# A change to a kernel

A Trainium2 kernel in raw Bass. Each change is traced through the code before it is run; then its result is given, and at the end why.

## The inputs

From the reference program:

~~~python
D_MODEL = 1024
BATCH = 1
SEQ = 512
DEPTH = 1
HEAD_DIM = 64
A_HEADS = 6
A_BRANCHES = ((128, 1), (512, 4), (2048, 16))
B_HEADS = 4
B_KEY_DIM = 32
B_VAL_DIM = 64
B_GATE_RANK = 16
B_GATE_TAU = 16.0
B_CHUNK = 16
C_HEADS = 6
C_BLOCK = 256
C_TOPK = 3
C_QCHUNK = 16
REL_BUCKETS = 32
REL_MAX_DIST = 2048
D_FF = 4 * D_MODEL
EPS = 1e-6
NEG_INF = -1e30
A_WIDTH = A_HEADS * HEAD_DIM
B_QK = B_HEADS * B_KEY_DIM
B_WIDTH = B_HEADS * B_VAL_DIM
C_WIDTH = C_HEADS * HEAD_DIM
MIX_WIDTH = A_WIDTH + B_WIDTH + C_WIDTH
IN_SIZES = (A_WIDTH, A_WIDTH, A_WIDTH, B_QK, B_QK, B_WIDTH, B_WIDTH, B_GATE_RANK, C_WIDTH, C_WIDTH, C_WIDTH)
IN_WIDTH = sum(IN_SIZES)
DEPTH_2 = 2
GRID_W = 64
CTX_LEN = 256
MLA_HEADS = 8
QK_NOPE = 64
QK_ROPE = 32
V_HEAD = 64
Q_LORA = 384
KV_LORA = 256
AXIS_ROPE = QK_ROPE // 2
ROPE_BASE = 10000.0
Q_BLOCK = 128
FNET_GROUPS = 4
FNET_GROUP_W = 64
FNET_W = FNET_GROUPS * FNET_GROUP_W
HYENA_W = 256
HYENA_CONV = 3
FILTER_EMB = 33
FILTER_ORDER = 64
OFF_Q = 0
def setup_inputs(seed=0):
    out = dict(first_inputs(seed))
    for name, value in second_inputs(seed + 1).items():
        if name != "x":
            out[name + "_2"] = value
    return out
def setup_inputs(seed=0):
    import zlib
    import numpy as np
    out = dict(_drawn_inputs(seed))
    spreads = {}
    factors = {'norm1_w': 3.53,
     'gla_b_a': 3.81,
     'gla_norm_w': 8.0,
     'norm2_w': 3.112,
     'final_norm_w': 2.7,
     'ctx_2': 4.752,
     'norm1_g_2': 3.416,
     'q_norm_g_2': 8.0,
     'kv_norm_g_2': 8.0,
     'hy_conv_b_2': 8.0,
     'hy_b1_2': 7.602,
     'hy_freq_2': 8.0,
     'hy_b2_2': 5.654,
     'norm2_g_2': 4.334}
    for name, (base, spread) in spreads.items():
        noise = np.random.default_rng([zlib.crc32(name.encode()), seed]).standard_normal(out[name].shape)
        drawn = base * np.exp(spread * noise) if base else spread * noise
        out[name] = __import__('jax').numpy.asarray(drawn.astype(out[name].dtype))
    for name, factor in factors.items():
        out[name] = (out[name] * factor).astype(out[name].dtype)
    return out
~~~

## The kernel

This version passes the check below. Parts that the changes do not touch are left out, as marked.

~~~python
import math
from contextlib import ExitStack
import numpy as np
import concourse.bass as bass
from concourse import mybir
F32 = mybir.dt.float32
F32R = mybir.dt.float32r
ALU = mybir.AluOpType
ACT = mybir.ActivationFunctionType
AX = mybir.AxisListType
P = 128
D = 1024
KT = D // P
S = 512
SC = 256
T2 = S + SC
# ... lines 17 to 26 left out
NOPE, ROPE = 64, 32
QL, KVL = 384, 256
HY = 256
SLOT = 1024
RING = 5
SPLIT_RING = 4
AHEAD = 2
GROUP = 4
# ... lines 35 to 100 left out
        lo, hi = math.log(1e-2) / 1.5, math.log(1e-2) / 0.3
# ... lines 102 to 128 left out
class Lane:
    def __init__(self, sem):
        self.sem, self.count, self.queue, self.seen = sem, 0, [], {}
    def wait(self, *after):
        for mark in marks(after):
            sem, value = mark
            if self.seen.get(id(sem), 0) < value:
                self.seen[id(sem)] = value
                self.queue.append(lambda eng, sem=sem, value=value: eng.wait_ge(sem, value))
    def issue(self, instruction, *after, signal=True):
        self.wait(*after)
        if signal:
            self.count += 1
            self.queue.append(lambda eng: instruction(eng).then_inc(self.sem, 1))
        else:
            self.queue.append(instruction)
        return (self.sem, self.count)
    def dma(self, sem, total, instruction, *after):
        self.wait(*after)
        self.queue.append(lambda eng: instruction(eng).then_inc(sem, 16))
        return (sem, total)
    def now(self):
        return (self.sem, self.count) if self.count else None
    def run(self, eng):
        for instruction in self.queue:
# ... lines 154 to 162 left out
def build(nc, dr, out_t, at, order):
    plan = at
    with ExitStack() as top:
        def sem(name):
            return top.enter_context(nc.semaphore(name))
        pe, dve, act, pool, sp = (Lane(sem(n)) for n in ("pe_step", "dve_step", "act_step", "pool_step", "sp_step"))
        lanes = [pe, dve, act, pool]
        holes = [[nc.sbuf_base + 31 & ~31, nc.sbuf_usable_end & ~31, []]]
        def sb(scope, name, shape, dtype=F32, high=False):
            size = 4 * int(np.prod(shape[1:])) + 31 & ~31
            got = next((h for h in (holes[::-1] if high else holes) if h[1] - h[0] >= size), None)
            if got is None:
                raise MemoryError(f"{name} {size}: {[(h[0], h[1] - h[0]) for h in holes]}")
            at, since = got[1] - size if high else got[0], got[2]
            got[0 if not high else 1] += -size if high else size
            if got[0] == got[1]:
                holes.remove(got)
            for lane in lanes:
                lane.wait(since)
            scope.callback(give_back, at, size)
            return nc.alloc_sbuf_tensor_at(name, shape, dtype, offset=at)
        def give_back(at, size):
# ... lines 185 to 188 left out
            while i + 1 < len(holes):
                a, b = holes[i], holes[i + 1]
                if a[1] == b[0]:
# ... lines 192 to 195 left out
                    holes[i:i + 2] = [[a[0], b[1], list(latest.values())]]
                else:
                    i += 1
        def fence():
            all_now = [lane.now() for lane in lanes]
            for lane in lanes:
                lane.wait(all_now)
# ... lines 203 to 208 stand in the diff
        MOD = sb(top, "modulation", [P, 2, 2, 48])
        GS = sb(top, "gain_scale", [P, 2, 2, 2, KT])
        gain_12 = sb(top, "gain_of_both_norms", [P, KT])
        rs = sb(top, "row_stats", [P, 12])
        psum = top.enter_context(nc.psum_tensor("psum", [P, 8, 512], F32))
        def vec(name, i=0, rows=P):
            return vecs[0:rows, VEC[name][0] + i:VEC[name][0] + i + 1]
        ring_sem = [sem(f"ring_{i}") for i in range(RING)]
# ... lines 217 to 220 left out
        split_free = [None] * SPLIT_RING
        split_mark, split_of = {}, {}
        n_split, n_split_used = [0], [0]
        def queue_loads(upto):
            while queued[0] <= upto and queued[0] < len(used if order is None else order):
# ... lines 226 to 228 left out
                name, index, width, _ = (used if order is None else order)[i]
                src = dr[name][index] if width == SLOT else dr[name][index][:, 0:width]
                landed_at[i] = dma(sp, ring_sem[i % RING], 16 * (i // RING + 1), ring[:, i % RING, 0:width], src,
                                   ring_free.get(i - RING))
                queued[0] += 1
        def load(name, index, width=SLOT, split=False):
# ... lines 235 to 242 left out
        def split_ahead(upto):
            while n_split[0] <= upto and n_split[0] < len(used if order is None else order):
                i = n_split[0]
                name, index, width, split = order[i] if order is not None else used[i]
                if split:
# ... lines 248 to 254 left out
                    hi = act.issue(lambda eng, k=k, src=src, width=width: eng.copy(WS[:, k, 0, 0:width], src),
                                   landed_at[i], split_free[k])
                    lo = v_tt(WS[:, k, 1, 0:width], src, WS[:, k, 0, 0:width].bitcast(F32), ALU.subtract, hi, split_free[k],
# ... lines 258 to 260 left out
                    n_split_used[0] += 1
                n_split[0] += 1
        def load_split(name, index, width=SLOT):
            i, _ = load(name, index, width, True)
            split_ahead(i + AHEAD if order is not None else i)
# ... lines 266 to 274 stand in the diff
                next_bank["one" if n == 2 else "pair"] = (b + n) % 8 if n == 2 else (b // 2 + 1) % 4
            return b
        def bank(b, w=512, n=1):
            if n == 1:
                return psum[:, b, 0:w]
            return psum[:, b:b + 2, :].rearrange("p b w -> p (b w)")[:, 0:w]
        def mm(out, lhsT, rhs, start, stop, *after, signal=False):
            return pe.issue(lambda eng: eng.matmul(out, lhsT, rhs, start=start, stop=stop), *after, signal=signal)
        side = [0]
        def copy(out, in_, *after):
            side[0] += 1
            if side[0] % 2:
                return act.issue(lambda eng: eng.copy(out, in_), *after)
            return dve.issue(lambda eng: eng.tensor_copy(out, in_), *after)
        def v_tt(out, a, b, op, *after, lane=None):
            return (lane or dve).issue(lambda eng: eng.tensor_tensor(out, a, b, op), *after)
        def v_ts(out, a, s1, s2, op0, op1, *after, lane=None):
            if s2 is None:
                return (lane or dve).issue(lambda eng: eng.tensor_scalar(out, a, s1, None, op0), *after)
            return (lane or dve).issue(lambda eng: eng.tensor_scalar(out, a, s1, s2, op0, op1), *after)
        def v_stt(out, a, s, b, op0, op1, *after):
            return dve.issue(lambda eng: eng.scalar_tensor_tensor(out=out, in0=a, scalar=s, in1=b, op0=op0, op1=op1), *after)
        def fn(out, in_, f, *after, **kw):
            return act.issue(lambda eng: eng.activation(out, in_, f, **kw), *after)
# ... lines 299 to 302 left out
        def neg_rowmax(out, in_, *after):
            return dve.issue(lambda eng: eng.tensor_reduce(out, in_, AX.X, ALU.max, negate=True), *after)
        def turn(out, in_, *after, signal=True):
            return pe.issue(lambda eng: eng.transpose(out, in_, C["ident"][:, :]), *after, signal=signal)
        def copy_on(lane, out, in_, *after):
            if lane is act:
                return act.issue(lambda eng: eng.copy(out, in_), *after)
            return lane.issue(lambda eng: eng.tensor_copy(out, in_), *after)
        def scan(out, decay, add, *after):
            return dve.issue(lambda eng: eng.tensor_tensor_scan(out, decay, add, 0.0, ALU.mult, ALU.add), *after)
        def dot(scratch, a, b, out, *after):
            return dve.issue(lambda eng: eng.tensor_tensor_reduce(out=scratch, in0=a, in1=b, scale=1.0, scalar=0.0,
                                                                  op0=ALU.mult, op1=ALU.add, accum_out=out), *after)
        def dma(lane, sem_, total, dst, src, *after):
            return lane.dma(sem_, total, lambda eng: eng.dma_start(dst, src), *after)
        X1, XB = [(0, S)], [(0, S), (S, T2)]
        got = {name: [sem("inputs_" + name), 0] for name in ("first", "rest", "strips", "context")}
# ... lines 320 to 326 stand in the diff
        small = {}
        for name, rows, cols in (("rel_bias", REL_BUCKETS, A_HEADS + C_HEADS), ("w_a2", B_RANK, P),
                                 ("fw1", 33, 128), ("fw2", 64, 128), ("fw3", 64, 1024)):
            small[name] = sb(top, "s_" + name, [P, cols])
            fetch(small[name][0:rows, :], dr[name])
        for n in C:
            if n not in ("ident", "ones"):
                loaded = fetch(C[n][:, :], dr["c_" + n])
        for lane in lanes:
# ... lines 336 to 349 left out
        def column_sums(sums):
            b, c = take(1), 0
            for s_ in sums:
                nt = (s_.hi - s_.lo) // P
# ... lines 354 to 360 left out
        def on_all_partitions(out, values, diagonal, *after):
            nt = values.shape[1]
# ... lines 363 to 368 left out
        def inverse_narrow(sums, n):
            b, m, nt = column_sums([sums])
# ... lines 371 to 373 left out
        def inverse_spread(nt, m):
            b = take(2)
            return b, on_all_partitions(bank(b, nt * P, 2), rs[:, 0:nt], SQ[:, 1, 0:nt * P], m, bank_free[b], bank_free[b + 1])
        def inverse(sums, n):
            return inverse_spread(*inverse_narrow(sums, n))
        def all_squares(src, nt, ranges, ready):
            sums = SquareSum(ranges)
            for t in range(nt):
                sums.add(src(t), ready[t] if isinstance(ready, list) else ready)
            return sums
        def normed(spread, src, dst, nt, ranges, gain):
            b, ready = spread
            out = []
            for t in range(nt):
                ms = []
                for r, (a, z) in enumerate(ranges):
                    ms.append(v_stt(dst(t)[:, a:z], src(t)[:, a:z], gain(t, r), bank(b + r, z - a), ALU.mult, ALU.mult, ready))
                out.append(ms)
            bank_free[b] = bank_free[b + 1] = ms
# ... lines 393 to 416 stand in the diff
            out = []
            for t in range(KT):
                m = copy_on(act, HS[:, 0, t, lo:hi], MIX[:, t, lo:hi])
                out.append(v_tt(HS[:, 1, t, lo:hi], MIX[:, t, lo:hi], HS[:, 0, t, lo:hi].bitcast(F32), ALU.subtract, m,
                                lane=pool if t % 2 else dve))
            return out
        def products(b, ranges, w_hi, w_lo, x, k, n, ready, signal):
            for w, part in ((w_hi, 0), (w_hi, 1), (w_lo, 0)):
                for r, (lo, hi) in enumerate(ranges):
                    m = mm(psum[:, b + r, 0:hi - lo], w, x(part, k, lo, hi), k == 0 and w is w_hi and part == 0,
# ... lines 427 to 445 stand in the diff
                G = sb(scope, f"hidden_{layer}", [P, 2, 2 * GROUP, width], F32R)
                act_tmp = sb(scope, f"hidden_tmp_{layer}", [P, 2, width])
                g_ready, g_read, tmp_read = {}, [None] * (2 * GROUP), [None, None]
# ... lines 449 to 467 stand in the diff
                        for i in range(2):
                            b = take(2)
                            for j in range(GROUP):
                                f = g * GROUP + j
                                k = f % (2 * GROUP)
                                w = WS[:, slot, :, (i * GROUP + j) * P:(i * GROUP + j + 1) * P]
                                last = products(b, ranges, w[:, 0, :], w[:, 1, :], lambda part, _, a, z, k=k: G[:, part, k, a:z], j, GROUP,
                                                [ready, g_ready[f]], j == GROUP - 1)
                            ms = []
                            for r, (a, z) in enumerate(ranges):
                                x, ps = X[:, m + i, a:z], psum[:, b + r, 0:z - a]
# ... lines 479 to 483 left out
                            if g == NGROUP - 1:
                                sums.add(X[:, m + i, :], ms)
                                if gained is not None:
                                    gained[0].add(X[:, m + i, :], ms, gained[1](m + i))
                        split_free[slot] = last
                        next(work, None)
                        if m % 4 == 0:
                            next(work, None)
                    for j in range(GROUP):
# ... lines 493 to 499 stand in the diff
                for _ in work:
                    pass
            return sums
# ... lines 503 to 509 stand in the diff
            items = [(u, i) for u, unit in enumerate(units) for i in range(len(unit[1]))]
            info = [dict() for _ in items]
            pt_read = [None] * NPT
            pt_done = {}
            def logits(n):
                u, i = items[n]
                head, qs, k0 = units[u]
                q0, w = qs[i]
                if heads is not None:
# ... lines 519 to 528 left out
            def exps(n):
# ... lines 530 to 532 left out
                free = info[n - NP]["pt"] if n >= NP else None
                if strip_of is not None:
                    m = v_stt(Pb[:, j, 0:w], s, scale, strip_of(d["head"], d["q0"], w), ALU.mult, ALU.add, d["logits"], free,
                              strips[0][d["head"]])
                    if items[n][1] == 3:
                        strips[1][d["head"]] = m
                        if d["head"] + 2 < 6:
                            strips[2](d["head"] + 2)
                    bank_free[d["bank"]] = m
# ... lines 542 to 550 stand in the diff
            def diag(n):
                d = info[n]
                j = n % NP
                m = recip(st[:, j, 3:4], st[:, j, 1:2], d["exp"])
                d["prob"] = fn(Pb[:, j, 0:d["w"]], Pb[:, j, 0:d["w"]], ACT.Identity, m, scale=st[:, j, 3:4])
            def turn_p(n):
                u, i = items[n]
                d = info[n]
                j = n % NP
                nk = d["w"] // P
                col = d["q0"] - units[u][1][0][0]
                last = None
                for g in range(0, nk, 4):
                    b = take(1, "turn")
                    gn = min(4, nk - g)
                    for t in range(gn):
                        last = turn(psum[:, b, t * P:(t + 1) * P], Pb[:, j, (g + t) * P:(g + t + 1) * P],
                                    d["prob"], bank_free[b] if t == 0 else None, signal=t == gn - 1)
                    m = copy(PT[:, u % NPT, g:g + gn, col:col + P], psum[:, b, 0:gn * P].rearrange("p (t q) -> p t q", q=P),
                             last, pt_read[u % NPT] if i == 0 else None)
# ... lines 571 to 578 stand in the diff
                wq = P * len(qs)
                nk = max(w for _, w in qs) // P
                r0 = 64 * (head % 2)
                for t in range(nk):
                    first = next(i for i, (_, w) in enumerate(qs) if w > t * P) * P
                    m = mm(psum[r0:r0 + DH, b, first:wq], v_of(head, k0 // P + t), PT[:, u % NPT, t, first:wq],
# ... lines 585 to 590 stand in the diff
                if 0 <= n + AHEAD_E < len(items):
                    exps(n + AHEAD_E)
                if 0 <= n + 1 < len(items):
                    diag(n + 1)
# ... lines 595 to 600 stand in the diff
        mod_cond = sem("mod_cond")
        ready_mod = {}
        cond_of = lambda v: X[:, 4 * v:4 * v + 4, S:T2]
        mod_conditions = [0]
        mod_loads = [0]
        def modulation(scope, tag, tiles_of):
            junk = sb(scope, "mod_scratch" + tag, [P, 4, D // 4])
            mod_ring = sb(scope, "mod_ring" + tag, [P, 2, 4, D // 4])
# ... lines 609 to 623 left out
            first = mod_loads[0]
            def fetch_tile(i):
# ... lines 626 to 628 left out
                return dma(pool, mod_sem[k], 16 * ((first + i) // 2 + 1), mod_ring[:, k, :, :],
                           dr["w_mod"][l, t].rearrange("p (t c) -> p t c", t=4), read[k])
            landed = {0: fetch_tile(0)}
            for i, (l, t) in enumerate(tiles_of):
# ... lines 633 to 642 left out
                for v in range(2):
                    n = 48 if l == 0 or v == 0 else 16
                    m = v_tt(MOD[:, l, v, 0:n], MOD[:, l, v, 0:n], vecs[:, b0:b0 + n], ALU.add, m)
                    for w in range(2):
                        if l == 1 and v == 1 and w == 1:
                            continue
                        n0 = VEC[f"n{w + 1}_{l}"][0]
                        sc = 24 * w + 8
                        m = v_stt(GS[:, l, w, v, :], MOD[:, l, v, sc:sc + 8], 1.0, vecs[:, n0:n0 + 8], ALU.add, ALU.mult, m)
        block1 = ExitStack()
        V = sb(block1, "values", [P, S // P, D])
        B_ = sb(block1, "gla_in", [P, 5, S])
        qk = [ExitStack(), ExitStack()]
# ... lines 656 to 662 stand in the diff
            def f(ps, a, z, mark):
                m = copy(dst, ps, mark)
                proj.append(m)
                return m
            return f
        NH = A_HEADS + C_HEADS
        ROWS = nc.dram_tensor("bias_scratch", [NH, STRIP], F32, kind="Internal").ap()
        STRIPS = nc.dram_tensor("strip_scratch", [NH, P, S], F32, kind="Internal").ap()
        strip_saved = [None, None]
        def make_strips(scope):
            s_rows = sem("bias_rows_saved")
            s_raw = [sem("strip_raw_0"), sem("strip_raw_1")]
            s_saved = [sem("strip_saved_0"), sem("strip_saved_1")]
# ... lines 676 to 702 left out
            for h in range(NH):
# ... lines 704 to 707 left out
                b = take(1)
                flipped[k] = mm(bank(b), flip[:, :], raw[:, k, :], True, True, loaded_raw[h], bank_free[b], signal=True)
                m = copy(out[:, k, :], bank(b), flipped[k], strip_saved[k])
                bank_free[b] = m
                strip_saved[k] = dma(pool, s_saved[k], 16 * (h // 2 + 1), STRIPS[h], out[:, k, :], m)
        dsts = [QK[0][:, i, :] for i in range(6)] + [B_[:, i, :] for i in range(4)] + [QK[1][:, i, :] for i in range(6)]
        beside = ExitStack()
        strips_made = make_strips(beside)
# ... lines 716 to 728 stand in the diff
                slot, ready = load_split("w_v1", (half, s))
                for j in range(2):
                    k = 2 * s + j
                    for part, w in ((0, 0), (1, 0), (0, 1)):
                        for t in range(4):
                            m = mm(bank(bs[t]), HS[:, part, k, t * P:(t + 1) * P], WS[:, slot, w, j * 512:(j + 1) * 512],
                                   k == 0 and part + w == 0, k == KT - 1 and w == 1, ready,
                                   bank_free[bs[t]] if k == 0 and part + w == 0 else None, signal=(j == 1 and t == 3 and w == 1))
                split_free[slot] = m
# ... lines 738 to 744 left out
        for _ in strips_made:
            pass
        for _ in modulated:
            pass
        for lane in lanes:
# ... lines 750 to 755 left out
        s_strip = [sem("strip_load_0"), sem("strip_load_1")]
# ... lines 757 to 830 left out
        with ExitStack() as scope:
# ... lines 832 to 883 left out
            work = states()
            p_read, e_read, acc_done = [None, None], [None, None], [None, None]
            ready = {}
# ... lines 887 to 921 left out
            for pr in range(2):
                sq, inv = E_[:, pr, :], D1[:, pr, :]
# ... lines 924 to 928 left out
                m = v_ts(inv, bank(b), EPS, None, ALU.add, None, m, pool.now())
                bank_free[b] = m
                m = fn(inv, inv, ACT.Sqrt, m)
                m = recip(inv, inv, m)
                m = v_stt(inv, inv, vec("gla_norm", pr), ACC[:, pr, :], ALU.mult, ALU.mult, m)
                gla[f"out_{pr}"] = v_tt(H[:, 3 + pr, 0:S], (la, e1)[pr][:, :], inv, ALU.mult, gate_r[pr], m)
        front.close()
        block1.close()
        with ExitStack() as tail:
# ... lines 938 to 949 stand in the diff
            squares_2 = sb(tail, "squares_with_gain", [P, 2, S])
            sums_gained = SquareSum(X1, squares_2)
            context_sums = []
            def beside_mlp(scope):
                yield from modulation(scope, "_b", [(0, t) for t in range(MOD_FIRST, 48)] + [(1, t) for t in range(48)])
                act.wait(dve.now())
                landed = fetch(X[:, :, S:T2], dr["ctx_t"], "context")
                for _ in range(3):
                    yield
                context_sums.append(SquareSum([(S, T2)]))
                for t in range(KT):
# ... lines 961 to 967 stand in the diff
            m1 = inverse_root(rs[:, 0:4], m1)
            m2 = v_tt(rs[:, 4:8], psum[:, b, 4:8], rs[:, 0:4], ALU.mult, m1)
            m2 = v_tt(rs[:, 4:8], rs[:, 4:8], rs[:, 0:4], ALU.mult, m2)
            m2 = v_ts(rs[:, 4:8], rs[:, 4:8], 1.0 / D, EPS, ALU.mult, ALU.add, m2)
            m = v_ts(rs[:, 8:10], psum[:, b, 8:10], 1.0 / D, EPS, ALU.mult, ALU.add, m)
            bank_free[b] = m
            m = inverse_root(rs[:, 4:10], [m, m2])
            m = v_tt(rs[:, 4:8], rs[:, 4:8], rs[:, 0:4], ALU.mult, m)
            b = take(2)
# ... lines 977 to 982 left out
        filter_sem = [sem("filter_saved_0"), sem("filter_saved_1")]
        filter_saves = [0]
        s_filter = sem("filter_load")
        filter_loads = [0]
        def make_filters(scope, l, streams, norms):
# ... lines 988 to 992 left out
            for si, (lo, hi, nm) in enumerate(streams):
                L = hi - lo
                nt = L // P
# ... lines 996 to 1008 left out
                slot, landed = load("tables", plan["emb_" + nm][0], L)
# ... lines 1010 to 1021 left out
                for t0 in range(0, nt, 2):
                    slot, landed = load("tables", plan["decay_" + nm][0] + t0 // 2)
                    for t in (t0, t0 + 1):
# ... lines 1025 to 1034 left out
                        saved[j] = dma(pool, filter_sem[j], 16 * ((filter_saves[0] + 1) // 2), FILTERS[l][nm][:, t], both[:, j], u1, u2)
# ... lines 1036 to 1052 left out
        for l in range(2):
            last_layer = l == 1
            RG = X1 if last_layer else XB
# ... lines 1056 to 1058 left out
            LAT = sb(layer, f"latents_{l}", [P, 5, T2])
            KR = sb(layer, f"k_rope_{l}", [P, T2])
            norms = sb(layer, f"filter_norms_{l}", [P, 2, 2])
            tmp = SQ
# ... lines 1063 to 1066 left out
            HS = sb(norm_in, f"normed_in_{l}", [P, 2, KT, T2], F32R)
            filters_made = {}
            gain = (lambda t, r: gain_12[:, t:t + 1] if r == 0 else GS[:, 0, 0, 1, t:t + 1]) if l == 0 else (
                lambda t, r: GS[:, 1, 0, r, t:t + 1])
            spread = (both_spread[0], [both_spread[1], final_ready, gain_both]) if l == 0 else inverse(sums, D)
            h_ready = normed_split(spread, HS, XB, gain, lambda t, r: MOD[:, l, r, t:t + 1])
            proj = []
            def keep2(dst):
                def f(ps, a, z, mark):
                    m = copy(dst[:, a:z], ps, mark)
                    proj.append(m)
                    return m
# ... lines 1079 to 1084 left out
            def kr_out(ps, a, z, mark):
                if a == 0:
                    m, m1 = rotated(KR[64:96, a:z], ps, a, [mark, h_ready])
                    proj.append(m)
                    return m
                m = copy(KR[64:96, a:z], ps[64:96], mark)
                proj.append(m)
                return m
            x_of = lambda part, k, a, z: HS[:, part, k, a:z]
            beside = ExitStack()
            filters = make_filters(beside, l, streams, norms)
            next(filters)
# ... lines 1097 to 1106 stand in the diff
                    next(filters, None)
            for _ in filters:
                pass
            for lane in lanes:
                lane.wait(proj, list(filters_made.values()))
# ... lines 1112 to 1114 left out
            H = sb(mix2, f"mix_2_{l}", [P, KT, T2], high=True)
# ... lines 1116 to 1118 left out
            def short_conv(i):
                m = fn(U[:, i, 0:hi_all], HU[:, i, 0:hi_all], ACT.Identity, bias=vecs[:, cb + i:cb + i + 1],
                       scale=vecs[:, cw + 6 + i:cw + 7 + i])
# ... lines 1122 to 1129 left out
                z_ready[i] = v_tt(Z(i)[:, 0:hi_all], Z(i)[:, 0:hi_all], U[:, 4 + i, 0:hi_all], ALU.mult, m)
            lat_q = lambda t: LAT[:, t, :]
            lat_kv = lambda t: LAT[:, 3 + t, :]
            narrow = [None]
            made_norm = {}
# ... lines 1135 to 1141 stand in the diff
                made_norm["kv"] = normed(inverse_spread(*narrow[0]), lat_kv, lat_kv, 2, XB, lambda t, r: vec(f"kvn_{l}", t))
            def to_narrow(n):
                def f():
                    narrow[0] = inverse_narrow(narrow[0], n)
                return f
            conv = lambda i: lambda: short_conv(i)
            z_of = lambda i: lambda: make_z(i)
            with ExitStack() as scope:
                A_ = sb(scope, f"fourier_mid_{l}", [P, T2 // P, 512])
# ... lines 1151 to 1158 left out
                def over_tokens(lo, hi, nm, works):
                    b = take(2)
                    i0, n_rows, wid = plan["fourier_" + nm]
                    L = hi - lo
                    nt = L // P
                    for t in range(nt):
                        slot, landed = load("tables", i0 + t, wid)
# ... lines 1166 to 1194 left out
            def make_values(ts):
                slot, landed = load("w_uv", l)
# ... lines 1197 to 1204 left out
            with ExitStack() as one:
# ... lines 1206 to 1257 left out
                def back(si, lo, hi, nm, y_done):
                    L = hi - lo
# ... lines 1260 to 1283 left out
                else:
# ... lines 1285 to 1287 left out
                    y_done, _ = multiply_spectra(*streams[1])
# ... lines 1289 to 1291 left out
            with ExitStack() as scope:
# ... lines 1293 to 1295 left out
                def make_pair(p):
# ... lines 1297 to 1299 left out
                    slot, landed = load("w_uq", (l, p), 2 * 3 * P)
                    for h in heads:
                        free = logits_done.get(h - 3)
# ... lines 1303 to 1317 left out
                    slot, landed = load("w_uk", (l, p), 2 * P)
# ... lines 1319 to 1332 left out
                units = []
                for h in range(MH):
                    units.append((h, [(P * i, T2) for i in range(4)], 0))
                    if not last_layer:
                        units.append((h, [(S + P * i, SC) for i in range(2)], S))
                making = [iter(())]
                def feed(h, first):
                    if first and h % 2 == 0:
                        for _ in making[0]:
                            pass
# ... lines 1343 to 1349 stand in the diff
                          heads=(feed, made, logits_done))
            layer.close()
            def gate(comp):
                return lambda m, a: MOD[:, l, 0 if a == 0 else 1, comp * 8 + m:comp * 8 + m + 1]
            with ExitStack() as tail:
                HS = sb(tail, f"mix_split_2_{l}", [P, 2, KT, T2], F32R)
# ... lines 1356 to 1373 stand in the diff
        for t in range(KT):
            m = dma(sp, stored, 16 * (t + 1), out_t[:, t, :], X[:, t, 0:S], done[t])
        sp.wait(m)
        if order is None:
            return used
        with nc.Block() as block:
            @block.tensor
            def _(eng):
                pe.run(eng)
            @block.vector
            def _(eng):
                dve.run(eng)
            @block.scalar
            def _(eng):
                act.run(eng)
            @block.gpsimd
            def _(eng):
                pool.run(eng)
            @block.sync
            def _(eng):
# ... lines 1394 to 1396 left out
def lay_out(a):
# ... lines 1398 to 1403 left out
    AQ, AK, AV, BQ, BK, BV, BR, BA, CQ, CK, CV, _ = np.cumsum([0, 384, 384, 384, 128, 128, 256, 256, 16, 384, 384, 384])
# ... lines 1405 to 1407 left out
    d["w_in1"] = np.stack([tiles(w, slice(s, s + P)) for s in starts] + [slots_of(ba)])
    wv = np.concatenate([w[:, AV:AV + 384], w[:, BV:BV + 256], w[:, CV:CV + 384]], 1)
    d["w_v1"] = np.ascontiguousarray(wv.reshape(4, 2, P, 2, 512).transpose(3, 0, 2, 1, 4).reshape(2, 4, P, 1024))
    d["w_out1"] = np.stack([tiles(a["w_out"][0], c) for c in cols(KT)])
    def ff2(w):
        return np.ascontiguousarray(w.reshape(NGROUP, GROUP, P, KT // 2, 2, P).transpose(0, 3, 2, 4, 1, 5).reshape(NGROUP, KT // 2, P, SLOT))
    d["w_ff1"] = np.stack([tiles(a["w_ff1"][0], c) for c in cols(FT)])
# ... lines 1415 to 1419 left out
    st = [P * i for i in range(5)] + [off_f + P * i for i in range(8)]
    pad = np.zeros((D, 64), np.float32)
    kr = [slots_of(np.concatenate([pad, w2[l][:, off_kr + j], w2[l][:, off_kr + swap]], 1)) for l in range(2)]
    d["w_in2"] = np.stack([np.stack([tiles(w2[l], slice(s, s + P)) for s in st] + [kr[l]]) for l in range(2)])
# ... lines 1424 to 1432 left out
    d["w_out2"] = np.stack([np.stack([tiles(a["w_out_2"][l], c) for c in cols(KT)]) for l in range(2)])
    d["w_mlp1"] = np.stack([np.stack([tiles(a["w_mlp1_2"][l], c) for c in cols(FT)]) for l in range(2)])
# ... lines 1435 to 1460 left out
def kernel(**inputs):
# ... lines 1462 to 1464 left out
    def blank():
        nc = bacc.Bacc("TRN2", target_bir_lowering=False, num_devices=1)
        dr = {n: nc.dram_tensor("in_" + n, a.shape, F32, kind="ExternalInput").ap() for n, a in arrays.items()}
        return nc, dr, nc.dram_tensor("out_t", (P, KT, S), F32, kind="ExternalOutput").ap()
    order = build(*blank(), at, None)
    nc, dr, out_t = blank()
# ... lines 1471 to 1474 left out
~~~

## The check

Each version is built for the chip and then run in the instruction-level simulator with its race detector on. The run must end, and the outputs must be finite and agree with the reference within bounds. A version can fail by a data race, a semaphore race, a deadlock, NaN or inf, wrong values, a read of memory that it has not written, or a refusal by the build. The simulator fills memory that was never written with NaN and refuses most reads of bytes that still belong to an earlier tile.

## Change 1, to the kernel above

~~~diff
--- before.py
+++ after.py
@@ -203,6 +203,7 @@
         ring = sb(top, "weight_ring", [P, RING, SLOT])
         WS = sb(top, "weight_split", [P, SPLIT_RING, 2, SLOT], F32R)
         SQ = sb(top, "squares", [P, 2, T2])
+        SQF = sb(top, "shifted", [P, T2])
         X = sb(top, "residual", [P, KT, T2])
         C = {n: sb(top, "c_" + n, [P, CONST_W[n]]) for n in CONSTS if n not in ("bucket_of", "log_reach", "flip")}
         vecs = sb(top, "vecs", [P, VECS])
@@ -266,9 +267,9 @@
             return split_of[i], split_mark[i]
         bank_free = [None] * 8
         next_bank = {"pair": 0, "one": 0, "turn": 0}
-        PAIRS, ONES, TURN = [0, 2, 4, 6], [0, 1, 2, 3, 4, 5, 6, 7], [6, 7]
+        PAIRS, ONES, TURN = [0, 2, 4, 6], [0, 1, 2, 3, 4, 5, 6, 7], [4, 5, 6, 7]
         def take(n=1, pool_=None):
-            kind, banks = (pool_, {"turn": TURN, "logits": [0, 2, 4], "row": [0, 1, 2, 3, 4, 5]}[pool_]) if pool_ else ("pair", PAIRS) if n == 2 else ("one", ONES)
+            kind, banks = (pool_, {"turn": TURN, "logits": [0, 2], "row": [0, 1, 2, 3]}[pool_]) if pool_ else ("pair", PAIRS) if n == 2 else ("one", ONES)
             b = banks[next_bank.get(kind, 0) % len(banks)]
             next_bank[kind] = next_bank.get(kind, 0) + 1
             if pool_ is None:
@@ -320,7 +321,8 @@
         def fetch(dst, src, group="rest"):
             got[group][1] += 16
             return dma(act, got[group][0], got[group][1], dst, src)
-        fetch(X[:, :, 0:S], dr["x_t"], "first")
+        x_sem = [sem(f"x_{i}") for i in range(4)]
+        x_landed = [dma(sp, x_sem[i], 16, X[:, 2 * i:2 * i + 2, 0:S], dr["x_t"][:, 2 * i:2 * i + 2, :]) for i in range(4)]
         for n in ("ident", "ones"):
             fetch(C[n][:, :], dr["c_" + n], "first")
         first_loaded = fetch(vecs[:, :], dr["vecs"], "first")
@@ -393,24 +395,37 @@
             return out
         def normed_split(spread, HS, ranges, gain, shift=None):
             b, ready = spread
-            out = []
+            out, tmp_made, split = [], {}, {}
             last = [None, None]
+            full = SQF[:, :]
+            full_read = None
+            def scaled(t):
+                tmp_made[t] = [v_stt(SQ[:, t % 2, a:z], X[:, t, a:z], gain(t, r), bank(b + r, z - a), ALU.mult, ALU.mult, ready, last[t % 2])
+                               for r, (a, z) in enumerate(ranges)]
+            scaled(0)
             for t in range(KT):
-                ms, tm = [], []
+                if t + 1 < KT:
+                    scaled(t + 1)
+                ms = []
                 for r, (a, z) in enumerate(ranges):
-                    m = v_stt(SQ[:, t % 2, a:z], X[:, t, a:z], gain(t, r), bank(b + r, z - a), ALU.mult, ALU.mult, ready, last[t % 2])
-                    tm.append(m)
+                    m = tmp_made[t][r]
                     tmp, hi, lo = SQ[:, t % 2, a:z], HS[:, 0, t, a:z], HS[:, 1, t, a:z]
                     if shift is None:
-                        m = act.issue(lambda eng, hi=hi, tmp=tmp: eng.copy(hi, tmp), m)
-                        m = v_tt(lo, tmp, hi.bitcast(F32), ALU.subtract, m, lane=pool)
+                        m = copy_on(act, hi, tmp, m)
+                        m = v_tt(lo, tmp, hi.bitcast(F32), ALU.subtract, m, lane=pool if t % 2 else dve)
+                    elif t % 2:
+                        h = fn(hi, tmp, ACT.Identity, m, bias=shift(t, r), scale=1.0)
+                        m = fn(full[:, a:z], tmp, ACT.Identity, m, full_read, bias=shift(t, r), scale=1.0)
+                        m = v_tt(lo, full[:, a:z], hi.bitcast(F32), ALU.subtract, m, h, lane=pool)
                     else:
                         m = fn(hi, tmp, ACT.Identity, m, bias=shift(t, r), scale=1.0)
                         m = v_stt(lo, tmp, shift(t, r), hi.bitcast(F32), ALU.add, ALU.subtract, m)
                     ms.append(m)
                 last[t % 2] = ms
+                if t % 2:
+                    full_read = ms
                 out.append(ms)
-            bank_free[b] = bank_free[b + 1] = tm
+            bank_free[b] = bank_free[b + 1] = tmp_made[KT - 1]
             return out
         def split_mix(HS, MIX, ranges):
             lo, hi = ranges[0][0], ranges[-1][1]
@@ -427,19 +442,17 @@
                            k == n - 1 and w is w_lo, ready, bank_free[b + r] if k == 0 and w is w_hi and part == 0 else None,
                            signal=signal and w is w_lo and r == len(ranges) - 1)
             return m
-        def product(chunks, x, x_ready, ranges, take_out):
-            b = take(2)
-            total = sum(c[2] for c in chunks)
-            k = 0
-            for name, index, nk in chunks:
-                slot, ready = load_split(name, index, nk * P)
-                for j in range(nk):
-                    last = products(b, ranges, WS[:, slot, 0, j * P:(j + 1) * P], WS[:, slot, 1, j * P:(j + 1) * P], x, k, total,
-                                    [ready, x_ready[k] if isinstance(x_ready, list) else x_ready], j == nk - 1)
-                    k += 1
-                split_free[slot] = last
-            for r, (lo, hi) in enumerate(ranges):
-                bank_free[b + r] = take_out(psum[:, b + r, 0:hi - lo], lo, hi, last)
+        def product(weights, x, x_ready, ranges, take_outs):
+            bs = [take(2) for _ in weights]
+            slots = [load_split(*w) for w in weights]
+            for k in range(KT):
+                for i, (b, (slot, ready)) in enumerate(zip(bs, slots)):
+                    last = products(b, ranges, WS[:, slot, 0, k * P:(k + 1) * P], WS[:, slot, 1, k * P:(k + 1) * P], x, k, KT,
+                                    [ready, x_ready[k] if isinstance(x_ready, list) else x_ready], k == KT - 1)
+                    if k == KT - 1:
+                        split_free[slot] = last
+                        for r, (lo, hi) in enumerate(ranges):
+                            bank_free[b + r] = take_outs[i](psum[:, b + r, 0:hi - lo], lo, hi, last)
         def mlp(layer, w1, w2, HS, ranges, x_ready, gate, work, gained=None):
             with ExitStack() as scope:
                 width = ranges[-1][1]
@@ -449,19 +462,22 @@
                 sums = SquareSum(ranges)
                 x_of = lambda part, k, a, z: HS[:, part, k, a:z]
                 lo, hi = ranges[0][0], ranges[-1][1]
-                def up(f):
-                    k, j = f % (2 * GROUP), f % 2
-                    ms = []
-                    def relu(ps, a, z, mark):
-                        r = act_tmp[:, j, a:z]
-                        got_it = fn(r, ps, ACT.Relu, mark, tmp_read[j])
-                        h = fn(G[:, 0, k, a:z], r, ACT.Square, got_it, g_read[k])
-                        sq = v_tt(r, r, r, ALU.mult, h, lane=pool)
-                        ms.append(v_tt(G[:, 1, k, a:z], r, G[:, 0, k, a:z].bitcast(F32), ALU.subtract, sq, g_read[k]))
-                        return got_it
-                    product([w1(f)], x_of, x_ready, ranges, relu)
-                    g_ready[f] = tmp_read[j] = ms
-                    next(work, None)
+                def up(*fs):
+                    def relu_of(f):
+                        k, j = f % (2 * GROUP), f % 2
+                        before, ms = tmp_read[j], []
+                        g_ready[f] = tmp_read[j] = ms
+                        def relu(ps, a, z, mark):
+                            r = act_tmp[:, j, a:z]
+                            got_it = fn(r, ps, ACT.Relu, mark, before)
+                            h = fn(G[:, 0, k, a:z], r, ACT.Square, got_it, g_read[k])
+                            sq = v_tt(r, r, r, ALU.mult, h, lane=pool)
+                            ms.append(v_tt(G[:, 1, k, a:z], r, G[:, 0, k, a:z].bitcast(F32), ALU.subtract, sq, g_read[k]))
+                            return got_it
+                        return relu
+                    product([w1(f) for f in fs], x_of, x_ready, ranges, [relu_of(f) for f in fs])
+                    for _ in fs:
+                        next(work, None)
                 def down(g):
                     for m in range(0, KT, 2):
                         slot, ready = load_split(*w2(g, m // 2))
@@ -493,7 +509,9 @@
                         g_read[(g * GROUP + j) % (2 * GROUP)] = last
                 for g in range(NGROUP + 1):
                     if g < NGROUP:
-                        for j in range(GROUP):
+                        if g == 0:
+                            up(0, 1)
+                        for j in range(2 if g == 0 else 0, GROUP):
                             up(g * GROUP + j)
                     if g > 0:
                         down(g - 1)
@@ -503,7 +521,7 @@
         def attention(scope, tag, units, scale, q_of, k_of, v_of, strip_of, put, kmax, work=iter(()), strips=None, heads=None):
             one = kmax <= 512
             AHEAD_L, AHEAD_E = (5, 3) if one else (3, 2)
-            NP, NPT = AHEAD_E + 1, 1 if one else 2
+            NP, NPT = AHEAD_E + 1, 2
             Pb = sb(scope, tag + "_prob", [P, NP, kmax])
             PT = sb(scope, tag + "_probT", [P, NPT, kmax // P, S])
             st = sb(scope, tag + "_stat", [P, NP, 4])
@@ -542,9 +560,8 @@
                     m = neg_rowmax(st[:, j, 0:1], Pb[:, j, 0:w], m)
                     m = fn(Pb[:, j, 0:w], Pb[:, j, 0:w], ACT.Exp, m, bias=st[:, j, 0:1], scale=1.0, accum_out=st[:, j, 1:2])
                 else:
-                    m = neg_rowmax(st[:, j, 2:3], s, d["logits"], free)
-                    m = v_ts(st[:, j, 0:1], st[:, j, 2:3], scale, None, ALU.mult, None, m)
-                    m = fn(Pb[:, j, 0:w], s, ACT.Exp, m, free, bias=st[:, j, 0:1], scale=scale, accum_out=st[:, j, 1:2])
+                    m = neg_rowmax(st[:, j, 0:1], s, d["logits"], free)
+                    m = fn(Pb[:, j, 0:w], s, ACT.Exp, m, free, bias=st[:, j, 0:1], scale=1.0, accum_out=st[:, j, 1:2])
                     for r in range(d["nb"]):
                         bank_free[d["bank"] + r] = m
                 d["exp"] = m
@@ -571,8 +588,11 @@
                     bank_free[b] = m
                     pt_done.setdefault(u, []).append(m)
                 d["pt"] = last
+                if waiting[0] is not None:
+                    values(waiting[0])
+                    waiting[0] = None
                 if i == len(units[u][1]) - 1:
-                    values(u)
+                    waiting[0] = u
             def values(u):
                 head, qs, k0 = units[u]
                 b = take(1, "turn")
@@ -585,6 +605,7 @@
                            t == 0, t == nk - 1, pt_done[u], bank_free[b] if t == 0 else None, signal=t == nk - 1)
                 pt_read[u % NPT] = m
                 bank_free[b] = put(head, psum[r0:r0 + DH, b, 0:wq], qs[0][0], qs[0][0] + wq, m)
+            waiting = [None]
             for n in range(-AHEAD_L, len(items)):
                 if 0 <= n + AHEAD_L < len(items):
                     logits(n + AHEAD_L)
@@ -595,6 +616,7 @@
                 if n >= 0:
                     turn_p(n)
                 next(work, None)
+            values(waiting[0])
             for _ in work:
                 pass
         mod_sem = [sem("mod_ring_0"), sem("mod_ring_1")]
@@ -656,7 +678,7 @@
         QK = [sb(qk[1 - g], f"q_and_k_{1 - g}", [P, 6, S]) for g in range(2)][::-1]
         HS_1 = ExitStack()
         HS = sb(HS_1, "normed_1", [P, 2, KT, S], F32R)
-        h_ready = normed_split(inverse(all_squares(lambda t: X[:, t, :], KT, X1, None), D), HS, X1, lambda t, r: vec("norm1", t))
+        h_ready = normed_split(inverse(all_squares(lambda t: X[:, t, :], KT, X1, [x_landed[t // 2] for t in range(KT)]), D), HS, X1, lambda t, r: vec("norm1", t))
         x_of = lambda part, k, a, z: HS[:, part, k, a:z]
         proj = []
         def keep(dst):
@@ -716,13 +738,15 @@
         modulated = modulation(beside, "_a", [(0, t) for t in range(MOD_FIRST)])
         next(strips_made)
         next(modulated)
-        for i, dst in enumerate(dsts):
-            product([("w_in1", i, KT)], x_of, h_ready, X1, keep(dst))
-            next(strips_made, None)
+        dsts.append(B_[:, 4, :])
+        product([("w_in1", 0), ("w_in1", 1)], x_of, h_ready, X1, [keep(dsts[0]), keep(dsts[1])])
+        for i in range(2, len(dsts)):
+            product([("w_in1", i)], x_of, h_ready, X1, [keep(dsts[i])])
             next(modulated, None)
+            if i > 2:
+                next(strips_made, None)
             if i > 3:
                 next(modulated, None)
-        product([("w_in1", 16, KT)], x_of, h_ready, X1, keep(B_[:, 4, :]))
         for half in range(2):
             bs = [take(1) for _ in range(4)]
             for s in range(4):
@@ -938,12 +962,15 @@
             HS = sb(tail, "mix_split_1", [P, 2, KT, S], F32R)
             ready = split_mix(HS, H, X1)
             sums = SquareSum(X1)
-            for m_ in range(KT):
-                def add_x(ps, a, z, mark, m_=m_):
+            def add_x(m_):
+                def f(ps, a, z, mark):
                     done = v_tt(X[:, m_, a:z], ps, X[:, m_, a:z], ALU.add, mark)
                     sums.add(X[:, m_, :], done)
                     return done
-                product([("w_out1", m_, KT)], lambda part, k, a, z: HS[:, part, k, a:z], ready, X1, add_x)
+                return f
+            x_of = lambda part, k, a, z: HS[:, part, k, a:z]
+            for ms in [(0, 1)] + [(i,) for i in range(2, KT)]:
+                product([("w_out1", i) for i in ms], x_of, ready, X1, [add_x(i) for i in ms])
             fence()
             mix1.close()
             h_ready = normed_split(inverse(sums, D), HS, X1, lambda t, r: vec("norm2", t))
@@ -961,7 +988,7 @@
                     context_sums[0].add(X[:, t, :], landed)
                     yield
             with ExitStack() as scope:
-                sums = mlp("1", lambda f: ("w_ff1", f, KT), lambda g, m: ("w_ff2", (g, m)), HS, X1, h_ready, None,
+                sums = mlp("1", lambda f: ("w_ff1", f), lambda g, m: ("w_ff2", (g, m)), HS, X1, h_ready, None,
                            beside_mlp(scope), (sums_gained, lambda t: vec("final1", t)))
             b, m, _ = column_sums([sums, sums_gained, context_sums[0]])
             m1 = v_ts(rs[:, 0:4], psum[:, b, 0:4], 1.0 / D, EPS, ALU.mult, ALU.add, m)
@@ -1097,10 +1124,12 @@
             tiles_in = [(i, RG, keep2(LAT[:, i, :])) for i in range(3)] + [(i, XB, keep2(LAT[:, i, :])) for i in range(3, 5)]
             tiles_in += [(13, XB, kr_out)] + [(7 + i, RG, keep2(HU[:, i, :])) for i in range(6)]
             tiles_in += [(5 + i, RG, keep2(FU[:, i, :])) for i in range(2)]
-            for n, (i, rg, out) in enumerate(tiles_in):
-                product([("w_in2", (l, i), KT)], x_of, h_ready, rg, out)
-                if l == 0 and n < 2:
-                    for t in range(4 * n, 4 * n + 4):
+            together = tiles_in[:2]
+            product([("w_in2", (l, i)) for i, _, _ in together], x_of, h_ready, RG, [out for _, _, out in together])
+            for n, (i, rg, out) in enumerate(tiles_in[2:]):
+                product([("w_in2", (l, i))], x_of, h_ready, rg, [out])
+                if l == 0 and n == 0:
+                    for t in range(KT):
                         m = v_stt(X[:, t, 0:S], X[:, t, 0:S], vec("final1", t), bank(final_bank), ALU.mult, ALU.mult, final_ready)
                     bank_free[final_bank] = m
                 else:
@@ -1135,7 +1164,9 @@
             def q_squares():
                 narrow[0] = all_squares(lat_q, 3, RG, None)
             def q_norm():
-                made_norm["q"] = normed(inverse_spread(*narrow[0]), lat_q, lat_q, 3, RG, lambda t, r: vec(f"qn_{l}", t))
+                nt, m = narrow[0]
+                m = v_ts(rs[:, 0:nt], rs[:, 0:nt], 1.0 / math.sqrt(NOPE + ROPE), None, ALU.mult, None, m)
+                made_norm["q"] = normed(inverse_spread(nt, m), lat_q, lat_q, 3, RG, lambda t, r: vec(f"qn_{l}", t))
             def kv_squares():
                 narrow[0] = all_squares(lat_kv, 2, XB, None)
             def kv_norm():
@@ -1343,7 +1374,7 @@
                     if first and h % 2 and h + 1 < MH:
                         making[0] = make_pair((h + 1) // 2)
                     next(making[0], None)
-                attention(scope, f"mla{l}", units, 1.0 / math.sqrt(NOPE + ROPE),
+                attention(scope, f"mla{l}", units, None,
                           lambda h, a, z: QH[0:96, h % 3, a:z], lambda h, a, z: KH[0:96, h % 3, a:z],
                           lambda h, t: VH[:, t, h * DH:(h + 1) * DH], None,
                           lambda h, ps, a, z, mark: copy(H[64 * (h % 2):64 * (h % 2) + 64, h // 2, a:z], ps, mark), T2,
@@ -1356,18 +1387,20 @@
                 ready = split_mix(HS, H, RG)
                 sums = SquareSum(RG)
                 x_of = lambda part, k, a, z: HS[:, part, k, a:z]
-                for m_ in range(KT):
+                def add_x(m_):
                     ms = []
-                    def add_x(ps, a, z, mark, m_=m_, ms=ms):
+                    def f(ps, a, z, mark):
                         ms.append(v_stt(X[:, m_, a:z], ps, gate(2)(m_, a), X[:, m_, a:z], ALU.mult, ALU.add, mark))
                         if z == RG[-1][1]:
                             sums.add(X[:, m_, :], ms)
                         return ms[-1]
-                    product([("w_out2", (l, m_), KT)], x_of, ready, RG, add_x)
+                    return f
+                for ms in [(0, 1)] + [(i,) for i in range(2, KT)]:
+                    product([("w_out2", (l, i)) for i in ms], x_of, ready, RG, [add_x(i) for i in ms])
                 fence()
                 mix2.close()
                 h_ready = normed_split(inverse(sums, D), HS, RG, lambda t, r: GS[:, l, 1, r, t:t + 1], lambda t, r: MOD[:, l, r, 24 + t:25 + t])
-                sums = mlp(f"2_{l}", lambda f: ("w_mlp1", (l, f), KT), lambda g, m: ("w_mlp2", (l, g, m)), HS, RG, h_ready, gate(5), iter(()))
+                sums = mlp(f"2_{l}", lambda f: ("w_mlp1", (l, f)), lambda g, m: ("w_mlp2", (l, g, m)), HS, RG, h_ready, gate(5), iter(()))
             fence()
         done = normed(inverse(sums, D), lambda t: X[:, t, :], lambda t: X[:, t, :], KT, X1, lambda t, r: vec("final2", t))
         stored = sem("stored")
~~~

### Trace

1. Hunks in order.
 - `SQF` [P, T2] F32: 3072 bytes per partition in the top scope.
 - `TURN` becomes [4,5,6,7], "logits" [0,2], "row" [0..3].
 - X arrives by four SP DMAs on `x_0..x_3`, no longer through group "first".
 - `normed_split`: `scaled(t + 1)` runs ahead; odd tiles take new act/pool paths through SQF.
 - `product` takes a list of weights and interleaves them over k.
 - `mlp`: `up(*fs)`, with `up(0, 1)` first.
 - `attention`: NPT 2 always, no scale step in the non-strip branch, `values` deferred by one item.
 - Call sites of `product`: w_in1, w_out1, w_in2, w_out2. `final1` scaling moves.
 - `q_norm` scales `rs` by 1/sqrt(96); the attention scale becomes None.

2. X loading. Each DMA writes `X[:, 2*i:2*i+2, 0:S]` from `dr["x_t"][:, 2*i:2*i+2, :]`, both [P,2,512], on its own semaphore, raised by 16 once. i=0 covers tiles 0,1 and i=3 covers 6,7. The squares wait on `x_landed[t // 2]`: t=0→0, t=5→2, t=7→3, and `all_squares` indexes a list. Does `scaled` read X unguarded? Its `ready` comes from a matmul over sums of all the squares, so all four landings precede it. Group "first" counts itself in `fetch`, so `first_loaded` becomes 48 and matches its three DMAs. The columns S:T2 are other bytes.

3. `normed_split`, SQ slots. `scaled(0)` writes SQ[0]. At t=0 `scaled(1)` writes SQ[1], which held the diagonal for `inverse_spread`; `ready` marks the matmuls that read it. At t=1 `scaled(2)` writes SQ[0] and waits on `last[0]`, set at the end of t=0. At t=6 `scaled(7)` waits on `last[1]` from t=5. At t=7 nothing further is issued. Do the `last` marks cover every reader? With shift, on odd t, `h` and `full` read tmp on act, and the pool subtraction waits `m, h`, so its mark covers both. On even t the closing `v_stt` waits the activation. Without shift the subtraction waits the copy.

4. SQF. Act writes `full[:, a:z]` before pool reads it (`m`). At t=3 act waits `full_read`, the pool marks of t=1. At the start of a later call `full_read` is None. The previous call's t=7 pool read is in `h_ready[7]`, which PE waits before its k=7 products, and act later reads PSUM behind PE marks and behind `fence()`. No unordered rewrite shows. Operands are SBUF for pool, legal under the Trainium skill's GPSIMD page; act takes a [P,1] bias. Two activations of the same tmp give the fp32 value and its rounded part, so hi+lo is right.
 `bank_free` gets `tmp_made[KT - 1]`. All bank readers are dve steps, each issued in order with an increment, so the last count covers the earlier ones.

5. `product` with two weights. With indices i, i+1: the first `load_split` splits up to i+2, the second up to i+3. Where all of them are split, these are four items in four WS slots. The split of i+3 then reuses the slot of the split before i, whose `split_free` was set by a finished product. Where i+4 is split too, the next single product splits it into the slot of i, freed at k=7. For `w_in1`, `w_out1` and `w_out2` the ring issues loads and splits in the same relative order as before, so there `ring_free` of five earlier is recorded no later relative to its successor.
 PSUM: first trip takes pairs such as 0,1 and 2,3; starts at k=0 hit different banks, so zero regions stay apart. At k=7, i=0 the take-out reads the first pair while PE writes the second: separate banks. The signal sits on the last matmul, and the Trainium skill's PSUM page has matmuls complete in program order, so the mark covers both ranges.

6. Held `final_bank`. Before, two pairs were taken before its reads ended; now the pair product takes two and tile 2 a third before `bank_free[final_bank] = m`. Can the third pair hold it? The printed `b = take(2)` takes pair p. If `final_bank` is a following `take(1)`, it lies in pair p+1 and "pair" moves on to p+2. The three takes are p+2, p+3 and p; p is the spread's pair, freed by `normed_split`. The fourth take would meet p+1, but that comes after the scaling. This closes if nothing else takes a bank between; lines 977-982 and the first step of `filters` are left out.

7. `mlp.up`. For fs=(0,1): j=0,1, k=0,1, `before` None for both. `relu_of` registers the list `ms` before it fills, but `down` reads `g_ready` only after the product. At f=2, `before` is the full list of f=0. The range gives 2,3 for g=0 and 0..3 later: each f once. The w_in1 loop: 0,1 then 2..16, with 17 dsts after the append; w_out and w_in2 likewise cover each index once.

8. Attention banks. For "row": at logits(n+5) exps have been issued up to n+2, so three are live in four banks. First trips: logits 0,1,2, exps 0, logits 3, exps 1, then logits 4 takes bank 0, already released. For "logits": at logits(n+3) exps reach n+1, so two are live in banks 0 and 2; logits 2 takes bank 0 after exps(0). Exactly enough. Does other work draw from "logits"? `make_pair`'s takes are left out; one such take would alias a live item. Nothing printed shows it.

9. Deferred `values`. Unit u's last item sets `waiting`; `values(u)` follows the first transposes of u+1, which fill PT[(u+1)%2]. Unit u+2's copies wait `pt_read[u % 2]`, already set. Copies with i>0 skip that wait, possibly on the other engine, but their `last` is a later PE count than `values(u)`, so it covers it. The final `values(waiting[0])` closes the last unit before the scope ends.

10. Softmax. `neg_rowmax` writes st[:, j, 0:1] = -max; the exponential uses scale 1.0. Waiting `free` (transposes of n-4 or n-3, after their exp) covers the old reader. The scale comes in `q_norm`: `inverse_spread(nt, m)` fixes the tuple's order, and q up-projection and rotation are linear, so logits are scaled once. The strip branch keeps `scale`; MLA has `strip_of` None.

11. Space: SQF adds 3072 bytes everywhere, the 512-wide PT another 8192. The total cannot be formed, since constants and several scopes are left out.

12. Weighing. No fault is certain. Remaining risks are the unseen bank takes beside attention and around `final_bank`, then space. The riskiest new access is logits reuse of banks 0 and 2, closed by `bank_free[d["bank"] + r] = m` in exps, issued one item before the reuse. The forecast is that the version passes.

Verdict before the run: it passes the check (chance of passing: 75 in 100).

### Result

The version passed the check.

## Why change 1 passed

A near version failed with a data race:

~~~text
PsumBankConflict: PSUM bank conflict (core 0): Activation READ(psum) and the earlier DVE READ(psum) both use PSUM bank 6, partitions 0-31, and nothing orders them: the earlier instruction is DVE instruction #934 and engine Activation is only synchronized with DVE instructions through #929.
[cut]
~~~

From that version to this one:

~~~diff
--- before.py
+++ after.py
@@ -1129,6 +1129,6 @@
             for n, (i, rg, out) in enumerate(tiles_in[2:]):
                 product([("w_in2", (l, i))], x_of, h_ready, rg, [out])
-                if l == 0 and n < 2:
-                    for t in range(4 * n, 4 * n + 4):
+                if l == 0 and n == 0:
+                    for t in range(KT):
                         m = v_stt(X[:, t, 0:S], X[:, t, 0:S], vec("final1", t), bank(final_bank), ALU.mult, ALU.mult, final_ready)
                     bank_free[final_bank] = m
~~~

The easiest place to break is the bank that `final_bank` names, read by the `final1` scaling of X while products of layer 0 keep taking pairs. The first `product` call now takes two pairs, and the product at n == 0 takes a third, so three are taken before the first scaling step. Pairs rotate over [0, 2, 4, 6], so a fourth `take(2)` can return the held one. `if l == 0 and n == 0:` with `for t in range(KT):` queues all eight reads before that take, and `bank_free[final_bank] = m` then carries the last DVE count, which the next product's first matmul waits for.

The near version used `n < 2` and `range(4 * n, 4 * n + 4)`. At n = 0 it released the bank after tiles 0 to 3. The product at n = 1 could then fill it, and its take-out copy read it, while the reads of tiles 4 to 7 were queued only afterwards. The message has Activation and DVE both reading bank 6, with Activation synchronised only through #929 and not #934. Likely #934 is one of those late scaling reads and bank 6 is `final_bank`; the message names neither. Those late reads would also likely have found product data instead of the norm factor (not run).

On a chip. No chip run of this version is shown, and a pass in the simulator leaves that open.

The trace in hindsight. Step 6 decided it: it counted the takes p+2, p+3, p and put the scaling before the fourth, which is the order the near version broke. Step 6 rested on left-out lines for where `final_bank` is taken and for the first step of `filters`; step 8 on the left-out takes of `make_pair`; step 11 formed no space total. The result settles, for the simulator, that the space fits and that no take there aliases a live bank in this run. Step 12 ranked the logits banks as riskiest, while the near run shows that the held bank was at least as tight.

To carry over. When a change makes one call take more PSUM pairs from a rotating set, recount the takes made while a bank is held outside the rotation, and check that its release mark is recorded after the last read and before the take that returns to it.
